# A change to a kernel

A Trainium2 kernel in raw Bass. Each change is traced through the code before it is run; then its result is given, and at the end why.

## The inputs

From the reference program:

~~~python
D_MODEL = 1024
BATCH = 1
SEQ = 128
DEPTH = 2
DEC_BATCH = 1
DEC_SEQ = 256
PAST_LEN = 128
GRID_W = 64
N_EVEN = (DEPTH + 1) // 2
N_ODD = DEPTH // 2
ROPE_THETA = 10000.0
Q_BLOCK = 128
EPS = 1e-6
DN_ALPHA = (2 * DEPTH) ** 0.25
DN_BETA = (8 * DEPTH) ** -0.25
H_A = 4
D_A = 64
H_B = 8
B_NOPE = 64
B_ROPE = 32
B_V = 64
B_QRANK = 256
B_KVRANK = 128
H_C = 8
G_C = 2
D_C = 64
H_D = 8
D_D = 64
NA_ROWS = 8
NA_COLS = 16
PEER_HEADS = 8
PEER_KEYS = 128
PEER_EXPERTS = PEER_KEYS * PEER_KEYS
PEER_DKEY = 256
PEER_TOPK = 16
PEER_CHUNK = 128
EVEN_SIZES = (H_A * 2 * D_A, H_A * 2 * D_A, H_A * 2 * D_A, B_QRANK, B_KVRANK, B_ROPE)
ODD_SIZES = (H_C * D_C, G_C * D_C, G_C * D_C, H_D * D_D, H_D * D_D, H_D * D_D)
EVEN_IN = 3 * H_A * 2 * D_A + B_QRANK + B_KVRANK + B_ROPE
ODD_IN = H_C * D_C + 2 * G_C * D_C + 3 * H_D * D_D
EVEN_MIX = H_A * 2 * D_A + H_B * B_V
ODD_MIX = H_C * D_C + H_D * D_D
kernel_name = 'hybrid_diffusion_prefix_step'
~~~

The reference program's inputs, by name, type and shape:

~~~text
x_prompt: float32 [1, 128, 1024]
x_sample: float32 [1, 256, 1024]
cache_a_k: float32 [1, 1, 128, 4, 2, 64]
cache_a_v: float32 [1, 1, 128, 4, 128]
cache_b_ckv: float32 [1, 1, 128, 128]
cache_b_kr: float32 [1, 1, 128, 32]
cache_c_k: float32 [1, 1, 128, 2, 64]
cache_c_v: float32 [1, 1, 128, 2, 64]
cache_d_k: float32 [1, 1, 128, 8, 64]
cache_d_v: float32 [1, 1, 128, 8, 64]
c: float32 [1, 1024]
c_ctx: float32 [1024]
w_mod: float32 [2, 1024, 6144]
b_mod: float32 [2, 6144]
ln1_g: float32 [2, 1024]
ln1_b: float32 [2, 1024]
ln2_g: float32 [2, 1024]
ln2_b: float32 [2, 1024]
ev_w_in: float32 [1, 1024, 1952]
ev_lam_q1: float32 [1, 64]
ev_lam_k1: float32 [1, 64]
ev_lam_q2: float32 [1, 64]
ev_lam_k2: float32 [1, 64]
ev_g_sub: float32 [1, 128]
ev_g_cq: float32 [1, 256]
ev_w_uq: float32 [1, 256, 768]
ev_g_ckv: float32 [1, 128]
ev_w_ukv: float32 [1, 128, 1024]
ev_w_out: float32 [1, 1024, 1024]
od_w_in: float32 [1, 1024, 2304]
od_g_qn: float32 [1, 64]
od_g_kn: float32 [1, 64]
od_rpb: float32 [1, 8, 15, 31]
od_w_out: float32 [1, 1024, 1024]
pk_w_q: float32 [2, 1024, 2048]
pk_k1: float32 [2, 128, 128]
pk_k2: float32 [2, 128, 128]
pk_u: float32 [2, 16384, 1024]
pk_v: float32 [2, 16384, 1024]
~~~

## The kernel

This version passes the check below. Parts that the changes do not touch are left out, as marked.

~~~python
from contextlib import ExitStack
import concourse.bass as bass
from concourse import mybir
F32 = mybir.dt.float32
U32 = mybir.dt.uint32
F32R = mybir.dt.float32r
F16 = mybir.dt.float16
ALU = mybir.AluOpType
ACT = mybir.ActivationFunctionType
AX = mybir.AxisListType
P = 128
D = 1024
KC = D // P
NT = 3
TOK = NT * P
# ... lines 16 to 20 left out
RING = 4
HEADS = 8
TOPK = 16
KEYS = 128
# ... lines 25 to 35 stand in the diff
IN_W = (1952, 2304)
MODS = LAYERS * 6 * KC
MOD_N = MODS * P
MOD_FIRST = 4
MOD_STAGES = {"mod_b": (4, 8), "mod_c": (12, 6), "mod_d": (18, 6)}
MOD_BATCHES = ((0, 16), (16, 56), (72, 24))
C_ID, C_IOTA, C_ONES, C_N = 0, 128, 256, 384
# ... lines 43 to 49 left out
A_VR = A_KR + 4 * 768
A_CA = A_VR + 4 * 512
A_CB = A_CA + 2 * 512
A_QT = A_CB + 256
A_KT = A_QT + 8 * TOK
A_P = A_KT + 8 * 512
A_PT = A_P + 2 * TOK
A_TMP = A_PT + 2 * TOK
A_TAB = A_TMP + 2048
A_MROW = A_TAB + T_N
# ... lines 60 to 66 stand in the diff
Q_TV = Q_IF + NT * 16 * 16
Q_TP = Q_TV + NT * 128
Q_AB = Q_TP + NT * 128
Q_ABF = Q_AB + 2 * NT * 128
Q_EQ = Q_ABF + 2 * NT * 128
Q_ID = Q_EQ + 2048
# ... lines 73 to 96 stand in the diff
    **dict.fromkeys(("gt_ps", "gt_evicted"), [4, 4, 4, 4]),
    **dict.fromkeys(("h_act", "xhi_act", "xlo_dve", "xlo_pool"), [3, 3, 3, 3]),
    **dict.fromkeys(("var", "std", "factors", "centred", "scaled"), [3, 3, 3, 3]),
    **dict.fromkeys(("qk_ps",), [16, 16, 10, 16]),
# ... lines 101 to 110 stand in the diff
    **dict.fromkeys(("s_ready",), [12, 12]),
    **dict.fromkeys(("pr_evicted",), [12, 15]),
    **dict.fromkeys(("o_turned", "oT_hi", "oT_ready"), [6, 6]),
    **dict.fromkeys(("it_ready", "pick_ps"), [3, 3]),
# ... lines 115 to 117 left out
def since(name, n):
    return sum(SIGNALS[name][:n])
def build(nc, a):
    ctx = ExitStack()
    with ctx:
        sems = {}
        def sem(name):
            if name not in sems:
                sems[name] = ctx.enter_context(nc.semaphore(name))
            return sems[name]
# ... lines 128 to 139 stand in the diff
        mod = sb("mod", MODS * 2)
        bmod = sb("bmod", MODS)
        cT = sb("cT", 16)
        cs = sb("cs", 16)
# ... lines 144 to 152 left out
        ss = sb("ss", 32)
        ss2 = sb("ss2", 32)
        ps = ctx.enter_context(nc.psum_tensor("ps", [P, 8, 512], F32))
        def ar(off, n):
            return arena[:, off:off + n]
        uq_w, ukv_w, ckvT = ar(A_KT, 1536), ar(A_KT + 1536, 1024), ar(A_KT + 2560, 512)
        cqT = ar(A_P, 2 * TOK)
        ident = const[:, C_ID:C_ID + 128]
# ... lines 161 to 167 stand in the diff
        def gate_room(n):
            return ar(Q_GT if n % 2 else A_GT, 2 * D).rearrange("p (c d) -> p c d", c=2)
        def norm_room(n):
            return ar(Q_LN if n % 2 else A_LN, 2 * D)
# ... lines 172 to 175 left out
        def f32(x):
            return x.bitcast(F32)
        slot = [ring[:, n * 1024:(n + 1) * 1024] for n in range(RING)]
        slot_hi = [ring_hi[:, n * 1024:(n + 1) * 1024] for n in range(RING)]
        slot_lo = [ring_lo[:, n * 1024:(n + 1) * 1024] for n in range(RING)]
        GL = ar(Q_GL, GLS * STOK).rearrange("p (s t) -> p s t", s=GLS)
        SW = ar(Q_SW, STOK)
        HP = ar(Q_HP, D)
        HSEL, GATEP, WSEL = (ar(Q_SEL + P * i, P) for i in range(3))
# ... lines 185 to 192 stand in the diff
        VR = ar(A_VR, 4 * 512).rearrange("p (b n) -> p b n", b=4)
        CA = ar(A_CA, 1024).rearrange("p (j n) -> p j n", j=2)
        CB = ar(A_CB, 256)
        QT = ar(A_QT, 8 * TOK).rearrange("p (j t) -> p j t", j=8)
# ... lines 197 to 202 left out
                return PR[:, t, c:c + n]
            return QR[:, t, c - 512:c - 512 + n] if l == 0 else PR[:, t, c + 256:c + 256 + n]
# ... lines 205 to 212 stand in the diff
        start, size, total = {}, {}, 0
        for l in range(LAYERS):
# ... lines 215 to 219 left out
        def turn_of(c):
            return c // RING + 1
# ... lines 222 to 228 stand in the diff
            split_turns.append(counts[c % RING])
        def split_turn(c):
            return split_turns[c]
        def u_chunk(l, b):
            c0 = start["uv", l]
# ... lines 234 to 240 stand in the diff
            return sem(f"slot_loaded{pos}")
        def wait_loaded(engine, c):
            engine.wait_ge(loaded(c % RING), 16 * (turn_of(c) + MOD_FIRST))
# ... lines 244 to 248 left out
        def mod_used(pos):
            return sem(f"mod_used{pos}")
        def hi_done(pos):
            return sem(f"slot_hi{pos}")
        def lo_done(pos):
            return sem(f"slot_lo{pos}")
        def used(pos):
            return sem(f"slot_used{pos}")
# ... lines 257 to 301 left out
        def _(sp):
            def load(c, src):
                pos = c % RING
                if c - RING in raw:
                    sp.wait_ge(used(pos), turn_of(c - RING))
                else:
                    sp.wait_ge(lo_done(pos), split_turn(c - RING))
                sp.dma_start(slot[pos], src).then_inc(loaded(pos), 16)
            def stream(stage, src, first=0, last=None):
                for c in range(first, src.shape[0] if last is None else last):
                    g = start[stage] + c
                    if g < RING:
                        sp.wait_ge(mod_used(g), MOD_FIRST)
                        sp.dma_start(slot[g], src[c]).then_inc(loaded(g), 16)
                    else:
                        load(g, src[c])
            def position_bias(n):
                r, h = n // HEADS, n % HEADS
                if n == 0:
                    sp.wait_ge(sem("skew"), 16)
# ... lines 322 to 324 left out
                sp.dma_start(dst, src).then_inc(sem("bias_in"), 16)
            for g in range(MOD_FIRST):
                for s in range(RING):
                    if g:
                        sp.wait_ge(mod_used(s), g)
                    sp.dma_start(slot[s], a["w_mod"][g * RING + s]).then_inc(loaded(s), 16)
            for l in range(LAYERS):
                stream(("in", l), a[f"w_in{l}"])
                for stage in (("mod_b", "mod_c"), ("mod_d",))[l]:
                    first, groups = MOD_STAGES[stage]
# ... lines 335 to 342 left out
                u, v = a["u"][l], a["v"][l]
                def store(b):
# ... lines 345 to 371 stand in the diff
        def _(pool):
            pool.dma_start(cT[:, :], a["cT"]).then_inc(sem("cT_in"), 16)
# ... lines 374 to 381 left out
            def store(dst, src, name):
                pool.dma_start(dst, src).then_inc(sem(name), 16)
            def low(c):
                pos = c % RING
                pool.wait_ge(hi_done(pos), split_turn(c))
                pool.tensor_tensor(slot_lo[pos], slot[pos], f32(slot_hi[pos]), ALU.subtract
                                   ).then_inc(lo_done(pos), 1)
            def split(first, last):
                for c in range(first, min(last, total)):
                    if c not in raw:
                        low(c)
            def ahead(stage, first=0, last=None):
                split(start[stage] + first + RING, start[stage] + (size[stage] if last is None else last) + RING)
            def features(n):
# ... lines 396 to 402 stand in the diff
                               ).then_inc(sem("ln_in"), 16)
            def norm_bias(n, t):
                pool.wait_ge(sem("scaled"), since("scaled", n) + t + 1)
                pool.tensor_tensor(Xv[:, t, :], Xv[:, t, :], norm_room(n)[:, D:2 * D], ALU.add
                                   ).then_inc(sem(f"x_ready{n + 1}"), 1)
            def gather(l, r):
                if r >= ROWS:
                    pool.wait_ge(sem("row_used"), since("row_used", l) + r - ROWS + 1)
                where, table = (ROWU, a["u_rows"]) if r < P else (ROWV, a["v_rows"])
                k = r % P
                pool.indirect_dma_start(row[r % ROWS], None, table, bass.IndirectOffsetOnAxis(where[:, k:k + 1], axis=0)
                                        ).then_inc(sem(f"row_in{r % ROWS}"), 16)
# ... lines 415 to 436 stand in the diff
            split(0, RING)
            for l in range(LAYERS):
# ... lines 439 to 465 left out
                if l == 0:
                    pool.dma_start(skew,
                                   a["rpb"].unsqueeze(1).to_broadcast([120, 64, 127])).then_inc(sem("skew"), 16)
# ... lines 469 to 476 left out
                first = start["q", l]
# ... lines 478 to 493 left out
        def _(pe):
            mm = pe.matmul
# ... lines 496 to 539 left out
            def gate(n, c, q, bank):
                pe.wait_ge(sem("diag"), since("diag", n) + c + 1)
                mm(ps[:, bank, :], ones, diag_room(n, c)[:, 512 * q:512 * q + 512], start=True, stop=True
                   ).then_inc(sem("gt_ps"), 1)
            def project(stage, width, columns, between=None):
                groups = (width + 511) // 512
                def share(g, q, t):
                    n = min(512, width - 512 * g)
                    pos = (start[stage] + 4 * g + q) % RING
# ... lines 549 to 583 left out
                pe.wait_ge(sem("xlo_dve"), since("xlo_dve", n) + t + 1)
                pe.wait_ge(sem("xlo_pool"), since("xlo_pool", n) + t + 1)
            def columns_of(c, out, first=0):
                pos = c % RING
                pe.wait_ge(lo_done(pos), split_turn(c))
                for k in range(KC):
                    r = slice(P * k, P * k + P)
                    ins = parts(out, (slot_hi[pos][:, r], slot_lo[pos][:, r]), (xh[:, k, first:], xl[:, k, first:]),
                                k == 0, k == KC - 1)
                ins.then_inc(used(pos), 1)
            def attention(l, g, mods=None):
                d, nk, kmap, _ = group(l, g)
# ... lines 596 to 612 left out
                for i in range(N + 3):
                    if i < N:
                        j, t = JOBS[i]
                        k0, kn = (0, P) if t == 0 else (P, TOK)
# ... lines 617 to 642 left out
            def latent():
# ... lines 644 to 667 left out
                for b in range(4):
                    for q in range(2):
                        pe.wait_ge(sem("up_ready"), n - 3)
                        mm(ps[:, 4 + n % 4, :], ckvT[:, P * b:P * b + P], ukv_w[:, 512 * q:512 * q + 512],
                           start=True, stop=True).then_inc(sem("up_ps"), 1)
                        n += 1
# ... lines 674 to 680 stand in the diff
                for c in range(17):
                    if c < 16:
# ... lines 683 to 697 left out
            def picks(l):
                pe.wait_ge(sem("s_ready"), since("s_ready", l) + 12)
# ... lines 700 to 775 stand in the diff
                n = 2 * l
# ... lines 777 to 807 left out
                project(("out", l), D, lambda t: pe.wait_ge(sem("oT_ready"), since("oT_ready", l) + 2 * t + 2),
# ... lines 809 to 815 left out
        def _(act):
            fn = act.activation
# ... lines 818 to 837 left out
            fn(lam[:, 2:4], lam[:, 0:2], ACT.Exp).then_inc(sem("lam_exp"), 1)
            def high(c):
                pos = c % RING
                wait_loaded(act, c)
                fn(slot_hi[pos], slot[pos], ACT.Copy).then_inc(hi_done(pos), 1)
            def done(c):
                act.wait_ge(used(c % RING), turn_of(c))
# ... lines 845 to 852 left out
            def features(n):
# ... lines 854 to 857 left out
                for t in range(NT):
# ... lines 859 to 870 stand in the diff
                   ).then_inc(sem("gt_evicted"), 1)
            def attention(l, g, mods=None):
                d, nk, kmap, scale = group(l, g)
                for n in range(1, 8 + nk, 2):
                    act.wait_ge(sem("qk_ps"), since("qk_ps", 2 * l + g) + n + 1)
                    if n < 8:
                        fn(QT[0:d, n, :], ps[0:d, 6 + n % 2, 0:TOK], ACT.Copy).then_inc(sem("qkT_act"), 1)
                        if (l, g) == (1, 0):
                            done(start["in", l] + size["in", l] - 4 + n // 2)
                    else:
                        fn(KT[0:d, n - 8, :], ps[0:d, 6 + n % 2, :], ACT.Copy).then_inc(sem("qkT_act"), 1)
                N = len(JOBS)
                biased = l == 1 and g == 1
                for i in range(N + 2):
                    if i < N:
                        j, t = JOBS[i]
                        kn = P if t == 0 else TOK
# ... lines 888 to 894 left out
                    if i >= 2:
                        m = i - 2
                        j, t = JOBS[m]
                        kn = P if t == 0 else TOK
# ... lines 899 to 901 left out
                        fn(PT[:, m % 2, 0:kn], ps[:, 2 + m % 2, 0:kn], ACT.Copy).then_inc(sem("pT_ready"), 1)
# ... lines 903 to 906 left out
            def root(dst, src, scale, wait, done, pieces=1):
                act.wait_ge(sem(wait), pieces)
                fn(dst, src, ACT.Sqrt, scale=scale, bias=epsc).then_inc(sem(done), 1)
            def queries(l):
                for q in range(2):
                    act.wait_ge(sem("hp_ps"), since("hp_ps", l) + q + 1)
                    fn(HP[:, 512 * q:512 * q + 512], ps[:, 4 + q, :], ACT.Copy).then_inc(sem("hp_ready"), 1)
                for c in range(17):
                    if c < 16:
                        g = start["q", l] + c
                        act.wait_ge(used(g % RING), turn_of(g))
                        if c >= 2:
                            act.wait_ge(sem("s_ps"), since("s_ps", l) + c - 1)
                        fn(ar(Q_QS, 2 * TOK)[:, TOK * (c % 2):TOK * (c % 2) + TOK], ps[:, 6 + c % 2, 0:TOK],
                           ACT.Copy).then_inc(sem("qs_ready"), 1)
                        done(g)
                    if c >= 1 and c % 4 == 0:
                        cg = c // 4 - 1
                        act.wait_ge(sem("s_ps"), since("s_ps", l) + 4 * cg + 4)
                        for t in range(NT):
                            o = Q_S + t * 2048 + 512 * cg
# ... lines 928 to 961 stand in the diff
                        exponents(1, P, STOK)
# ... lines 963 to 995 stand in the diff
            def deviation(n, t):
                act.wait_ge(sem("var"), since("var", n) + t + 1)
                fn(rstd[:, t:t + 1], mv[:, 2 * t + 1:2 * t + 2], ACT.Sqrt, bias=epsc).then_inc(sem("std"), 1)
# ... lines 999 to 1003 left out
            for l in range(LAYERS):
                n = 2 * l
                features(n)
                for g in range((IN_W[l] + 511) // 512):
# ... lines 1008 to 1012 left out
                    for t in range(NT):
                        if last and t < NT - 1:
                            act.wait_ge(sem("rows_ps"), since("rows_ps", n) + t + 1)
                        elif last:
                            c = start["in", l] + 4 * g + 3
                            act.wait_ge(used(c % RING), turn_of(c))
# ... lines 1019 to 1079 left out
        def _(dve):
            linked = [0]
            def link(ins):
                linked[0] += 1
                ins.then_inc(sem("dve_link"), 1)
                dve.wait_ge(sem("dve_link"), linked[0])
            tt, ts, stt = dve.tensor_tensor, dve.tensor_scalar, dve.scalar_tensor_tensor
# ... lines 1087 to 1119 left out
            def features(n):
                l, w = n // 2, n % 2
                if n:
                    dve.wait_ge(sem(f"state{(n - 1) // 2}"), 64)
                for t in range(NT):
# ... lines 1125 to 1136 stand in the diff
                    tt(diag_room(n, c).rearrange("p (k n) -> p k n", k=KC),
                       ident.unsqueeze(1).to_broadcast([P, KC, P]),
                       modv[:, l, 3 * w + 2, :, c:c + 1].to_broadcast([P, KC, P]), ALU.mult
                       ).then_inc(sem("diag"), 1)
            def out_columns(l):
                for b in range(6):
# ... lines 1143 to 1145 left out
                    tt(xl[:, 4 * q:4 * q + 4, r], ps[:, b, :].rearrange("p (k n) -> p k n", k=4),
                       f32(xh[:, 4 * q:4 * q + 4, r]), ALU.subtract).then_inc(sem("oT_ready"), 1)
            def norm(n):
# ... lines 1149 to 1153 left out
                def residual(t):
                    sampled = n % 2 == 0 or t > 0
                    if n % 2:
                        if t:
                            c = v_chunk(n // 2, KEYS - 1)
                            dve.wait_ge(used(c % RING), turn_of(c))
                    else:
                        c = start["out", n // 2]
                        if t == 0:
                            dve.wait_ge(used((c + 3) % RING), turn_of(c + 3))
                        if t < NT - 1:
                            dve.wait_ge(sem("rows_ps"), since("rows_ps", n + 1) + t + 1)
                        else:
                            dve.wait_ge(used((c + 7) % RING), turn_of(c + 7))
# ... lines 1168 to 1197 left out
            def rope(x, heads, half, cosv, sinv, done=None):
                tmp = TMP[:, 0:heads * 2 * half].rearrange("p (h n) -> p h n", h=heads)
                def over(v):
                    return v.unsqueeze(1).to_broadcast([P, heads, v.shape[-1]])
# ... lines 1202 to 1280 left out
            def attention(l, g):
                d, nk, kmap, scale = group(l, g)
# ... lines 1283 to 1297 left out
                for i in range(N + 3):
                    m = i - 3
                    if i < N:
                        j, t = JOBS[i]
                        kn = P if t == 0 else TOK
# ... lines 1303 to 1319 left out
                    if m >= 0:
                        j, t = JOBS[m]
                        c0, dv = out_cols(l, g, j)
# ... lines 1323 to 1339 left out
            def retrieve(l):
# ... lines 1341 to 1385 left out
                def pairs(first, last):
                    r, n = P * first, P * (last - first)
                    pos = ar(Q_TP + r, n).bitcast(U32)
# ... lines 1389 to 1412 left out
                first, second = ar(Q_ID, P), ar(Q_ID + NT * P, P)
# ... lines 1414 to 1417 left out
                dve.tensor_copy(ss[:, 24:25], ss[:, 0:1]).then_inc(sem("p_rows"), 1)
                winners(1, NT)
                gates(0, 0, 1, GATEP)
# ... lines 1421 to 1462 stand in the diff
                    row_in(k)
                    dve.tensor_tensor_reduce(row[k % ROWS], row[k % ROWS], HP, 1.0, 0.0, ALU.mult, ALU.add,
                                             HSEL[:, k:k + 1]).then_inc(sem("row_used"), 1)
# ... lines 1466 to 1468 left out
                def accumulate(k):
                    row_in(P + k)
                    x = row[(P + k) % ROWS]
                    if k:
                        dve.wait_ge(sem("row_used"), at["row_used"] + P + k)
# ... lines 1474 to 1518 stand in the diff
            for l in range(LAYERS):
                n = 2 * l
# ... lines 1521 to 1532 left out
def kernel(**inputs):
# ... lines 1534 to 1563 left out
    c0 = np.clip(qc - 8, 0, 48)
# ... lines 1565 to 1613 left out
~~~

## The check

Each version is built for the chip and then run in the instruction-level simulator with its race detector on. The run must end, and the outputs must be finite and agree with the reference within bounds. A version can fail by a data race, a semaphore race, a deadlock, NaN or inf, wrong values, a read of memory that it has not written, or a refusal by the build. The simulator fills memory that was never written with NaN and refuses most reads of bytes that still belong to an earlier tile. The race detector takes semaphore waits and drains, with what follows from them, as order. Queue order serves between TensorE's matmuls and transposes, except in the row-tile case below; on another engine it does not order a compute instruction's write after an earlier compute instruction's read, whatever the distance. It also counts as data races, when nothing orders them, two engines on one PSUM bank and 32-partition quadrant, reads included; two matmuls from different row tiles of one tiling mode into one bank and quadrant; and two Pool instructions in which different Q7 cores both read or both write the same 16 partitions, the cores being counted from each operand's start partition. A wait on an engine's compute instruction covers its earlier compute instructions. Most reads of SBUF or PSUM bytes last written under another tensor's name are refused, padding included.

## Change 1, to the kernel above

~~~diff
--- before.py
+++ after.py
@@ -25,11 +25,10 @@
 STOK = TOK - P
 QUARTER = 32
 PIECE = 8
-PAIRS = STOK // PIECE
-G_N = QUARTER * STOK
+PIECES = STOK // PIECE
 SPILL = 64
 PLAIN = 36
-HF_ROW = 3
+BUILT = 62
 ROWS = 6
 GLS = 4
 G_SCALE = 16384.0
@@ -60,7 +59,10 @@
 A_MCOL = A_MROW + 512
 A_N = A_MCOL + 512
 A_BIAS, A_SC = A_QR, A_QR + 4096
-Q_S = 0
+SLAB = 44096
+Q_G = SLAB - KEYS * STOK
+S_HI = 29760
+Q_S = Q_G
 Q_V = Q_S + NT * 16 * 128
 Q_I = Q_V + NT * 16 * 16
 Q_IF = Q_I + NT * 16 * 16
@@ -73,24 +75,25 @@
 Q_QS = Q_ID + 3 * NT * 128
 Q_W32 = Q_QS
 Q_KEYS = Q_QS + 2 * TOK
-assert A_CA <= Q_KEYS and Q_KEYS + 2 * KEYS <= A_QT
-Q_OA = 2 * G_N
+assert Q_KEYS + 2 * KEYS <= A_TAB and A_N <= S_HI
 OA_N = KEYS * PIECE // 2
-OB_N = QUARTER * PIECE
+Q_HFS = 0
+Q_HP = Q_HFS + KC * STOK
+Q_GL = Q_HP + D
+Q_SEL = Q_GL + GLS * STOK
+Q_ROWS = Q_SEL + 5 * P
+Q_HFP = Q_ROWS
+Q_OA = Q_ROWS
 Q_OB = Q_OA + 2 * OA_N
-Q_E2 = Q_OB + 2 * OB_N * 2
-Q_IOT = Q_E2 + OB_N
-Q_IT = Q_IOT + OA_N
-Q_SW = Q_IT + 2 * STOK
-Q_GL = Q_SW + STOK
-Q_HP = Q_GL + GLS * STOK
-Q_SEL = Q_HP + D
-Q_IOE = Q_SEL + 5 * P
-Q_ROWS = Q_IOE + KEYS // 2
-assert Q_KEYS + 2 * KEYS <= Q_OA
-ARENA = max(A_N, Q_ROWS + ROWS * D)
+Q_E2 = Q_OB + 4 * OA_N
+Q_IOT = Q_E2 + 2 * OA_N
+Q_IOE = Q_IOT + OA_N
+Q_IT = Q_IOE + KEYS // 2
+Q_LO = Q_IT + 3 * STOK // 2
+Q_SW = Q_LO + STOK
+assert Q_SW + STOK <= Q_G and Q_ROWS + ROWS * D <= Q_G
 A_GT, A_LN, A_DIAG, A_WORK = A_QT, A_KT, A_P, A_QT + 2 * D
-Q_GT, Q_LN, Q_DIAG, Q_WORK = 3 * D, 5 * D, 7 * D, Q_OA
+Q_GT, Q_LN, Q_DIAG, Q_WORK = Q_G, Q_G + 2 * D, Q_G + 4 * D, Q_G + 5 * D
 SIGNALS = {
     **dict.fromkeys(("h_turned",), [6, 6, 6, 6]),
     **dict.fromkeys(("diag",), [2, 2, 2, 2]),
@@ -101,10 +104,9 @@
     **dict.fromkeys(("qkT_dve", "qkT_act"), [8, 8, 5, 8]),
     **dict.fromkeys(("sc_ps", "p_ready", "pT_ready", "pT_ps", "o_ps", "o_ready", "mx"), [24, 24, 24, 24]),
     **dict.fromkeys(("rows_ps",), [2, 2, 2, 2]),
-    **dict.fromkeys(("g_ps", "g_ready", "oh_ready", "e2_ready"), [3 * PAIRS, 3 * PAIRS]),
+    **dict.fromkeys(("g_ps", "g_ready", "oh_ready", "e2_ready", "lo_ready"), [PIECES, PIECES]),
     **dict.fromkeys(("gelu", "w_ready"), [128, 128]),
     **dict.fromkeys(("row_used",), [256, 256]),
-    **dict.fromkeys(("summed",), [128, 128]),
     **dict.fromkeys(("hp_ps", "hp_ready"), [2, 2]),
     **dict.fromkeys(("p_rows", "p_dots", "p_gelu"), [1, 1]),
     **dict.fromkeys(("s_ps", "qs_ready"), [16, 16]),
@@ -128,12 +130,17 @@
         def sb(name, n):
             return ctx.enter_context(nc.sbuf_tensor(name, [P, n], F32))
         ring = sb("ring", RING * 1024)
-        arena = sb("arena", ARENA)
+        slab_at = nc.sbuf_base
+        arena = sb("arena", SLAB)
         X = sb("x", 3 * D)
         def sbr(name, n):
             return ctx.enter_context(nc.sbuf_tensor(name, [P, n], F32R))
-        ring_hi, ring_lo = sbr("ring_hi", RING * 1024), sbr("ring_lo", RING * 1024)
-        x_hi, x_lo = sbr("x_hi", KC * TOK), sbr("x_lo", KC * TOK)
+        def in_slab(name, first, n):
+            return nc.alloc_sbuf_tensor_at(name, [P, n], F32R, offset=slab_at + 4 * first)
+        ring_hi, ring_lo = (in_slab(name, S_HI + RING * 1024 * i, RING * 1024) for i, name in
+                            enumerate(("ring_hi", "ring_lo")))
+        x_hi, x_lo = (in_slab(name, S_HI + 2 * RING * 1024 + KC * TOK * i, KC * TOK) for i, name in
+                      enumerate(("x_hi", "x_lo")))
         cs_parts = sbr("silu_parts", KC * 4 + P)
         const = sb("const", C_N)
         rows = sb("rows", R_N)
@@ -161,7 +168,13 @@
         iota = const[:, C_IOTA:C_IOTA + 128]
         ones = const[:, C_ONES:C_ONES + 128]
         Xv = X[:, :].rearrange("p (t d) -> p t d", t=NT)
-        HFS = [ar(at, KC * TOK).rearrange("p (k t) -> p k t", k=KC) for at in (0, Q_ROWS + HF_ROW * D)]
+        HF = ar(0, KC * TOK).rearrange("p (k t) -> p k t", k=KC)
+        HFS = ar(Q_HFS, KC * STOK).rearrange("p (k t) -> p k t", k=KC)
+        HFP = ar(Q_HFP, KC * P).rearrange("p (k t) -> p k t", k=KC)
+        def modulated(n, k, kn, t):
+            if n % 2 == 0:
+                return HF[:, k:kn, P * t:P * t + P]
+            return HFS[:, k:kn, P * t - P:P * t] if t else HFP[:, k:kn, :]
         xh = x_hi[:, :].rearrange("p (k t) -> p k t", k=KC)
         xl = x_lo[:, :].rearrange("p (k t) -> p k t", k=KC)
         modv = mod[:, :].rearrange("p (c l j k) -> p l j k c", c=2, l=LAYERS, j=6)
@@ -185,8 +198,11 @@
         ROWU, ROWV = (ar(Q_SEL + P * i, P).bitcast(U32) for i in (3, 4))
         row = [ar(Q_ROWS + D * i, D) for i in range(ROWS)]
         OA = ar(Q_OA, 2 * OA_N).bitcast(F16).rearrange("p (b e t) -> p b e t", b=2, e=KEYS)
-        OB = ar(Q_OB, 4 * OB_N).bitcast(F16).rearrange("p (b j x) -> p b j x", b=2, j=2)
-        E2 = ar(Q_E2, OB_N).bitcast(F16)
+        OB = ar(Q_OB, 4 * OA_N).bitcast(F16).rearrange("p (b j t e) -> p b j t e", b=2, j=2, t=PIECE)
+        E2 = ar(Q_E2, 2 * OA_N).bitcast(F16).rearrange("p (b t e) -> p b t e", b=2, t=PIECE)
+        IOE = ar(Q_IOE, KEYS // 2).bitcast(F16)
+        LO32 = ar(Q_LO, STOK)
+        G = ar(Q_G, KEYS * STOK).rearrange("p (e t) -> p e t", e=KEYS)
         PR = ar(A_PR, 3 * 2304).rearrange("p (t n) -> p t n", t=NT)
         QR = ar(A_QR, 3 * 768).rearrange("p (t n) -> p t n", t=NT)
         KR = ar(A_KR, 4 * 768).rearrange("p (b h n) -> p b h n", b=4, h=8)
@@ -205,8 +221,7 @@
         BIAS = ar(A_BIAS, 4096).rearrange("p (t h n) -> p t h n", t=2, h=8)
         SC = ar(A_SC, 2 * TOK).rearrange("p (j t) -> p j t", j=2)
         IOT = ar(Q_IOT, OA_N).bitcast(F16).rearrange("p (e t) -> p e t", e=KEYS)
-        IOE = ar(Q_IOE, KEYS // 2).bitcast(F16)
-        IT16 = ar(Q_IT, 2 * STOK).bitcast(F16).rearrange("p (q t) -> p q t", q=4)
+        IT16 = ar(Q_IT, 3 * STOK // 2).bitcast(F16).rearrange("p (q t) -> p q t", q=3)
         MROW = ar(A_MROW, 512)
         ktab = ar(Q_KEYS, 2 * KEYS)
         lq = lambda j: ar(A_TMP + 256 + 64 * j, 64)
@@ -222,7 +237,7 @@
         raw = set()
         for l in range(LAYERS):
             c0 = start["uv", l]
-            raw.update(range(c0, c0 + PLAIN), range(c0 + SPILL, c0 + 2 * SPILL), range(c0 + 130, c0 + 256, 2), (c0 + 255,))
+            raw.update(range(c0, c0 + 2 * KEYS))
         split_turns, counts = [], [0] * RING
         for c in range(total):
             counts[c % RING] += c not in raw
@@ -234,7 +249,12 @@
             return c0 + b if b < SPILL else c0 + 128 if b == SPILL else c0 + 129 + 2 * (b - SPILL - 1)
         def v_chunk(l, b):
             c0 = start["uv", l]
-            return c0 + SPILL + b if b < SPILL else c0 + 255 if b == KEYS - 1 else c0 + 130 + 2 * (b - SPILL)
+            return c0 + SPILL + (b + GLS) % SPILL if b < SPILL else c0 + 255 if b == KEYS - 1 else c0 + 130 + 2 * (b - SPILL)
+        def pieces_of(b):
+            def due(b):
+                return PIECES * min(b, BUILT - PLAIN) // (BUILT - PLAIN)
+            return range(due(b - PLAIN), due(b - PLAIN + 1))
+        MIDDLE = [(b - GLS) % SPILL for b in range(SPILL)]
         def row_turn(l, r):
             return l * len(range(r % ROWS, 2 * P, ROWS)) + r // ROWS + 1
         def loaded(pos):
@@ -345,27 +365,21 @@
                     sp.wait_ge(sem("gelu"), since("gelu", l) + b + 1)
                     sp.dma_start(gl_dram[b], GL[:, b % GLS, :]).then_inc(sem(f"gl_stored{b % GLS}"), 16)
                 def fetch(b):
-                    if b < GLS:
-                        sp.wait_ge(sem(f"gl_stored{b}"), 16 * (SPILL // GLS) * (l + 1))
-                    else:
-                        c = v_chunk(l, b - GLS)
-                        sp.wait_ge(used(c % RING), turn_of(c))
+                    sp.wait_ge(sem(f"gl_stored{b % GLS}"), 16 * (SPILL // GLS - 1) * (l + 1))
                     sp.dma_start(GL[:, b % GLS, :], gl_dram[b]).then_inc(sem(f"gl_loaded{b % GLS}"), 16)
                 src_of = {u_chunk(l, b): u[b] for b in range(KEYS)}
                 src_of.update({v_chunk(l, b): v[b] for b in range(KEYS)})
                 c0 = start["uv", l]
-                for c in range(c0, c0 + 8):
+                for c in range(c0, c0 + RING):
                     load(c, src_of[c])
                 for b in range(SPILL):
-                    store(b)
-                    if b + 8 < SPILL + RING:
-                        load(c0 + b + 8, src_of[c0 + b + 8])
-                for b in range(GLS):
-                    fetch(b)
-                for b in range(SPILL):
-                    if b + GLS < SPILL:
-                        fetch(b + GLS)
-                    load(c0 + b + 68, src_of[c0 + b + 68])
+                    load(c0 + b + RING, src_of[c0 + b + RING])
+                    if b < SPILL - GLS:
+                        store(b)
+                for i in range(SPILL):
+                    load(c0 + SPILL + RING + i, src_of[c0 + SPILL + RING + i])
+                    if i < SPILL - GLS:
+                        fetch(MIDDLE[i + GLS])
                 for c in range(c0 + 132, c0 + 256):
                     load(c, src_of[c])
         @block.gpsimd
@@ -396,7 +410,7 @@
                 for t in range(NT):
                     pool.wait_ge(sem("xhi_act"), since("xhi_act", n) + t + 1)
                     r = slice(P * t, P * t + P)
-                    pool.tensor_tensor(xl[:, 4:8, r], HFS[n % 2][:, 4:8, r], f32(xh[:, 4:8, r]), ALU.subtract
+                    pool.tensor_tensor(xl[:, 4:8, r], modulated(n, 4, 8, t), f32(xh[:, 4:8, r]), ALU.subtract
                                        ).then_inc(sem("xlo_pool"), 1)
             def norm_rows(n):
                 pool.dma_start(norm_room(n), a["ln"][n:n + 1, :].rearrange("a n -> (a n)").partition_broadcast(P)
@@ -415,22 +429,10 @@
             def experts(l):
                 c0 = start["uv", l]
                 pool.wait_ge(sem("p_rows"), l + 1)
-                for r in range(HF_ROW):
-                    gather(l, r)
-                for b in range(PLAIN, PLAIN + RING):
-                    low(c0 + b)
-                pool.wait_ge(used((c0 + PLAIN - 1) % RING), turn_of(c0 + PLAIN - 1))
-                for r in range(HF_ROW, ROWS):
-                    gather(l, r)
-                r = ROWS
-                for b in range(PLAIN + RING, SPILL):
-                    low(c0 + b)
-                    for _ in range(2 if 2 * (b - RING - PLAIN) >= PAIRS else 1):
-                        gather(l, r)
-                        r += 1
-                for r in range(r, 2 * P):
-                    if r == 216:
-                        pool.wait_ge(sem("w_ready"), since("w_ready", l) + 3 * QUARTER)
+                pool.wait_ge(sem("g_ps"), since("g_ps", l) + PIECES)
+                for r in range(2 * P):
+                    if r == 200:
+                        pool.wait_ge(sem("w_ready"), since("w_ready", l) + QUARTER)
                         norm_rows(2 * l + 1)
                     gather(l, r)
                 split(c0 + 2 * KEYS, c0 + 2 * KEYS + RING)
@@ -674,7 +676,7 @@
             def prompt_rows(l):
                 for q in range(2):
                     for k in range(4):
-                        ins = pe.transpose(ps[:, 4 + q, P * k:P * k + P], HFS[1][:, 4 * q + k, 0:P], ident)
+                        ins = pe.transpose(ps[:, 4 + q, P * k:P * k + P], HFP[:, 4 * q + k, :], ident)
                     ins.then_inc(sem("hp_ps"), 1)
             def retrieve(l):
                 pe.wait_ge(sem("keys_in"), 16 * (l + 1))
@@ -700,76 +702,60 @@
                 pe.wait_ge(sem("picked"), since("picked", l) + 1)
                 for q in range(3):
                     for t in range(1, NT):
-                        ins = pe.transpose(ps[:, 2 + q, P * t - P:P * t],
+                        ins = pe.transpose(ps[:, 3 + q, P * t - P:P * t],
                                            ar(Q_ID, 9 * 128)[:, 128 * (NT * q + t):128 * (NT * q + t) + 128], ident)
                     ins.then_inc(sem("pick_ps"), 1)
             def experts(l):
-                at = {name: since(name, l) for name in ("gelu", "w_ready", "g_ps", "g_ready", "oh_ready")}
+                at = {name: since(name, l) for name in ("gelu", "w_ready", "g_ready", "oh_ready", "lo_ready")}
                 def build(p):
                     pe.wait_ge(sem("oh_ready"), at["oh_ready"] + p + 1)
-                    if p < PAIRS:
-                        bank, width = p % 2, 2 * QUARTER
-                        if p >= 2:
-                            pe.wait_ge(sem("g_ready"), at["g_ready"] + p - 1)
-                    else:
-                        bank, width = 7, QUARTER
-                        pe.wait_ge(sem("g_ready"), at["g_ready"] + p)
-                    ob = OB[:, p % 2, :, 0:width * PIECE].rearrange("p j (t e) -> p j t e", e=width)
+                    pe.wait_ge(sem("lo_ready"), at["lo_ready"] + p + 1)
+                    if p >= 2:
+                        pe.wait_ge(sem("g_ready"), at["g_ready"] + p - 1)
                     for t in range(PIECE):
                         for j in range(2):
-                            ins = mm(ps[:, bank, width * t:width * t + width], OA[:, p % 2, :, t], ob[:, j, t, :],
-                                     start=(j == 0), stop=(j == 1))
+                            ins = mm(ps[:, 2 * (p % 2) + t // 4, P * (t % 4):P * (t % 4) + P], OA[:, p % 2, :, t],
+                                     OB[:, p % 2, j, t, :], start=(j == 0), stop=(j == 1))
                     ins.then_inc(sem("g_ps"), 1)
-                def hidden(b, bank):
+                def hidden(b):
                     if b >= 2:
                         pe.wait_ge(sem("gelu"), at["gelu"] + b - 1)
-                    if b >= PLAIN:
-                        columns_of(u_chunk(l, b), ps[:, bank, 0:STOK], P)
-                        return
                     c = u_chunk(l, b)
                     wait_loaded(pe, c)
                     for k in range(KC):
-                        ins = mm(ps[:, bank, 0:STOK], slot[c % RING][:, P * k:P * k + P], HFS[1][:, k, P:],
+                        ins = mm(ps[:, 6 + b % 2, 0:STOK], slot[c % RING][:, P * k:P * k + P], HFS[:, k, :],
                                  start=(k == 0), stop=(k == KC - 1))
                     ins.then_inc(used(c % RING), 1)
                 def outer(b):
                     c = v_chunk(l, b)
                     wait_loaded(pe, c)
-                    pe.wait_ge(sem("w_ready"), at["w_ready"] + b + 1)
+                    pe.wait_ge(sem("w_ready"), at["w_ready"] + (b + 1 if b >= SPILL else MIDDLE.index(b) + 1))
                     for t in range(1, NT):
                         for q in range(2):
                             ins = mm(ps[:, t + 3 * q, :], GL[:, b % GLS, P * t - P:P * t],
-                                     slot[c % RING][:, 512 * q:512 * q + 512], start=(b == 0), stop=(b == KEYS - 1),
+                                     slot[c % RING][:, 512 * q:512 * q + 512], start=(b == MIDDLE[0]), stop=(b == KEYS - 1),
                                      skip_group_check=True)
                     ins.then_inc(used(c % RING), 1)
                 for b in range(PLAIN):
-                    hidden(b, 6 + b % 2)
+                    hidden(b)
                 picks(l)
                 for b in range(PLAIN, SPILL):
-                    hidden(b, 6 + b % 2)
-                    if 2 * (b - PLAIN) < PAIRS:
-                        build(2 * (b - PLAIN))
-                        build(2 * (b - PLAIN) + 1)
+                    hidden(b)
+                    for p in pieces_of(b):
+                        build(p)
                 pe.wait_ge(sem("it_ready"), since("it_ready", l) + 3)
-                pe.wait_ge(sem("g_ready"), at["g_ready"] + PAIRS)
-                pe.wait_ge(sem("gelu"), at["gelu"] + SPILL)
-                for b in range(SPILL):
-                    if b >= QUARTER:
-                        build(PAIRS + b - QUARTER)
+                pe.wait_ge(sem("g_ready"), at["g_ready"] + PIECES)
+                for b in MIDDLE:
                     outer(b)
-                hidden(SPILL, 6)
+                hidden(SPILL)
                 for b in range(SPILL, KEYS):
                     if b + 1 < KEYS:
-                        hidden(b + 1, 6 - 6 * ((b + 1) % 2))
-                    if b < SPILL + QUARTER:
-                        build(2 * PAIRS + b - SPILL)
+                        hidden(b + 1)
                     m = b - KEYS + 4
                     if m >= 0:
-                        if m == 0:
-                            pe.wait_ge(sem("g_ready"), at["g_ready"] + 3 * PAIRS)
-                        else:
+                        if m:
                             pe.wait_ge(sem("gt_evicted"), since("gt_evicted", 2 * l + 1) + m)
-                        gate(2 * l + 1, m // 2, m % 2, 7)
+                        gate(2 * l + 1, m // 2, m % 2, 0)
                     outer(b)
             pe.wait_ge(sem("const_in"), 16)
             for l in range(LAYERS):
@@ -859,12 +845,12 @@
                     r = slice(P * t, P * t + P)
                     act.wait_ge(sem("h_turned"), since("h_turned", n) + 2 * t + 2)
                     for k in range(4):
-                        ins = fn(HFS[w][:, 4 + k, r], ps[:, 2 * t + 1, P * k:P * k + P], ACT.Identity,
+                        ins = fn(modulated(n, 4 + k, 5 + k, t)[:, 0, :], ps[:, 2 * t + 1, P * k:P * k + P], ACT.Identity,
                                  scale=modv[:, l, 3 * w + 1, 4 + k, COND[t]:COND[t] + 1],
                                  bias=modv[:, l, 3 * w, 4 + k, COND[t]:COND[t] + 1])
                     ins.then_inc(sem("h_act"), 1)
                     act.wait_ge(sem("h_act"), since("h_act", n) + t + 1)
-                    fn(xh[:, 4:8, r], HFS[w][:, 4:8, r], ACT.Copy).then_inc(sem("xhi_act"), 1)
+                    fn(xh[:, 4:8, r], modulated(n, 4, 8, t), ACT.Copy).then_inc(sem("xhi_act"), 1)
             def gate_row(n, m, bank):
                 act.wait_ge(sem("gt_ps"), since("gt_ps", n) + m + 1)
                 fn(gate_room(n)[:, m // 2, 512 * (m % 2):512 * (m % 2) + 512], ps[:, bank, :], ACT.Copy
@@ -928,34 +914,36 @@
                             fn(ar(o, 512), ps[:, t + 3 * (cg % 2), :], ACT.Copy
                                ).then_inc(sem("s_ready"), 1)
             def experts(l):
-                at = {name: since(name, l) for name in ("gelu", "w_ready", "g_ps", "g_ready")}
-                def gelu(b, bank):
+                at = {name: since(name, l) for name in ("g_ps", "e2_ready")}
+                def gelu(b):
                     c = u_chunk(l, b)
                     act.wait_ge(used(c % RING), turn_of(c))
                     if GLS <= b < SPILL:
-                        act.wait_ge(sem(f"gl_stored{b % GLS}"), 16 * (SPILL // GLS * l + b // GLS))
+                        act.wait_ge(sem(f"gl_stored{b % GLS}"), 16 * ((SPILL // GLS - 1) * l + b // GLS))
                     if b >= SPILL:
-                        c = v_chunk(l, b - GLS)
+                        c = start["uv", l] + 2 * SPILL - GLS + b - SPILL if b < SPILL + GLS else v_chunk(l, b - GLS)
                         act.wait_ge(used(c % RING), turn_of(c))
-                    fn(GL[:, b % GLS, :], ps[:, bank, 0:STOK], ACT.Gelu).then_inc(sem("gelu"), 1)
+                    fn(GL[:, b % GLS, :], ps[:, 6 + b % 2, 0:STOK], ACT.Gelu).then_inc(sem("gelu"), 1)
+                def low_products(p):
+                    act.wait_ge(sem("e2_ready"), at["e2_ready"] + p + 1)
+                    if p >= 2:
+                        act.wait_ge(sem("g_ps"), at["g_ps"] + p - 1)
+                    for t in range(PIECE):
+                        col = PIECE * p + t
+                        ins = fn(OB[:, p % 2, 1, t, :], E2[:, p % 2, t, :], ACT.Copy, scale=LO32[:, col:col + 1])
+                    ins.then_inc(sem("lo_ready"), 1)
                 def part(p):
                     act.wait_ge(sem("g_ps"), at["g_ps"] + p + 1)
-                    if p < PAIRS:
-                        bank, width, half = p % 2, 2 * QUARTER, 0
-                    else:
-                        bank, width, half = 7, QUARTER, p // PAIRS - 1
-                    gv = ar(G_N * half, width * STOK).rearrange("p (e t) -> p e t", e=width)
-                    col = PIECE * (p % PAIRS)
-                    fn(gv[:, :, col:col + PIECE],
-                       ps[:, bank, 0:PIECE * width].rearrange("p (t e) -> p e t", t=PIECE), ACT.Copy
-                       ).then_inc(sem("g_ready"), 1)
+                    for h in range(2):
+                        col = PIECE * p + 4 * h
+                        ins = fn(G[:, :, col:col + 4],
+                                 ps[:, 2 * (p % 2) + h, :].rearrange("p (t e) -> p e t", t=4), ACT.Copy)
+                    ins.then_inc(sem("g_ready"), 1)
                 def exponents(i, first, n):
                     act.wait_ge(sem("tv_ready"), since("tv_ready", l) + i + 1)
                     fn(ar(Q_TV + first, n), ar(Q_TV + first, n), ACT.Exp).then_inc(sem("tv_exp"), 1)
                 for b in range(SPILL):
-                    gelu(b, 6 + b % 2)
-                    if PLAIN <= b + RING < SPILL:
-                        high(u_chunk(l, b + RING))
+                    gelu(b)
                     if b == 12:
                         exponents(0, 0, P)
                     if b == 29:
@@ -963,33 +951,25 @@
                     if b == PLAIN - 1:
                         for q in range(3):
                             act.wait_ge(sem("pick_ps"), since("pick_ps", l) + q + 1)
-                            fn(IT16[:, q, :] if q < 2 else SW, ps[:, 2 + q, 0:STOK], ACT.Copy,
+                            fn(IT16[:, q, :] if q < 2 else SW, ps[:, 3 + q, 0:STOK], ACT.Copy,
                                scale=1.0 if q < 2 else G_SCALE).then_inc(sem("it_ready"), 1)
-                    if 0 <= 2 * (b - PLAIN) < PAIRS:
-                        part(2 * (b - PLAIN))
-                        part(2 * (b - PLAIN) + 1)
-                act.wait_ge(sem("w_ready"), at["w_ready"] + QUARTER)
-                for b in range(QUARTER, SPILL):
-                    part(PAIRS + b - QUARTER)
-                    if b == SPILL - 2:
-                        high(u_chunk(l, SPILL))
-                high(u_chunk(l, SPILL + 1))
-                gelu(SPILL, 6)
-                high(u_chunk(l, SPILL + 2))
-                act.wait_ge(sem("w_ready"), at["w_ready"] + 2 * QUARTER)
+                        low_products(0)
+                    if b >= PLAIN:
+                        for p in pieces_of(b):
+                            if p + 1 < PIECES:
+                                low_products(p + 1)
+                            part(p)
                 for b in range(SPILL, KEYS):
+                    if b == SPILL:
+                        gelu(b)
                     if b + 1 < KEYS:
-                        gelu(b + 1, 6 - 6 * ((b + 1) % 2))
-                    if b + 3 < KEYS:
-                        high(u_chunk(l, b + 3))
-                    if b < SPILL + QUARTER:
-                        part(2 * PAIRS + b - SPILL)
-                    if b == SPILL:
+                        gelu(b + 1)
+                    if b == SPILL + 18:
                         act.wait_ge(sem("p_dots"), l + 1)
                         fn(WSEL, HSEL, ACT.Gelu).then_inc(sem("p_gelu"), 1)
                     m = b - KEYS + 4
                     if m >= 0:
-                        gate_row(2 * l + 1, m, 7)
+                        gate_row(2 * l + 1, m, 0)
                 for c in range(start["uv", l] + 2 * KEYS - RING, start["uv", l] + 2 * KEYS):
                     done(c)
             epsc = lam[:, 5:6]
@@ -1125,12 +1105,12 @@
                     r = slice(P * t, P * t + P)
                     dve.wait_ge(sem("h_turned"), since("h_turned", n) + 2 * t + 1)
                     for k in range(4):
-                        ins = ts(HFS[w][:, k, r], ps[:, 2 * t, P * k:P * k + P],
+                        ins = ts(modulated(n, k, k + 1, t)[:, 0, :], ps[:, 2 * t, P * k:P * k + P],
                                  modv[:, l, 3 * w + 1, k, COND[t]:COND[t] + 1],
                                  modv[:, l, 3 * w, k, COND[t]:COND[t] + 1], ALU.mult, ALU.add)
                     link(ins)
-                    link(dve.tensor_copy(xh[:, 0:4, r], HFS[w][:, 0:4, r]))
-                    tt(xl[:, 0:4, r], HFS[w][:, 0:4, r], f32(xh[:, 0:4, r]), ALU.subtract).then_inc(sem("xlo_dve"), 1)
+                    link(dve.tensor_copy(xh[:, 0:4, r], modulated(n, 0, 4, t)))
+                    tt(xl[:, 0:4, r], modulated(n, 0, 4, t), f32(xh[:, 0:4, r]), ALU.subtract).then_inc(sem("xlo_dve"), 1)
             def diagonals(n):
                 l, w = n // 2, n % 2
                 for c in range(2):
@@ -1421,42 +1401,31 @@
                 pairs(1, NT)
                 gates(1, 1, NT, ar(Q_ID + 7 * P, STOK)).then_inc(sem("picked"), 1)
             def experts(l):
-                at = {name: since(name, l) for name in ("gelu", "w_ready", "g_ps", "oh_ready", "e2_ready", "row_used",
-                                                         "summed")}
+                at = {name: since(name, l) for name in ("gelu", "w_ready", "g_ps", "lo_ready", "e2_ready", "row_used")}
                 dve.wait_ge(sem("it_ready"), since("it_ready", l) + 3)
                 link(dve.tensor_copy(IT16[:, 2, :], SW))
-                link(tt(IT16[:, 3, :], SW, IT16[:, 2, :], ALU.subtract))
+                link(tt(LO32, SW, IT16[:, 2, :], ALU.subtract))
                 def one_hots(p):
-                    width = 2 * QUARTER if p < PAIRS else QUARTER
-                    e0 = 0 if p < PAIRS else QUARTER * (p // PAIRS + 1)
-                    col = PIECE * (p % PAIRS)
-                    def it(q, n):
-                        return IT16[:, q, col:col + PIECE].unsqueeze(2).to_broadcast([P, PIECE, n])
-                    ob = OB[:, p % 2, :, 0:width * PIECE].rearrange("p j (t e) -> p j t e", e=width)
-                    e2 = E2[:, 0:width * PIECE].rearrange("p (t e) -> p t e", e=width)
-                    if p:
-                        dve.wait_ge(sem("oh_ready"), at["oh_ready"] + p)
-                    tt(e2, it(1, width), IOE[:, e0:e0 + width].unsqueeze(1).to_broadcast([P, PIECE, width]), ALU.is_equal
+                    col = slice(PIECE * p, PIECE * p + PIECE)
+                    def over(q):
+                        return IT16[:, q, col].unsqueeze(2).to_broadcast([P, PIECE, KEYS])
+                    if p >= 2:
+                        dve.wait_ge(sem("lo_ready"), at["lo_ready"] + p - 1)
+                    tt(E2[:, p % 2], over(1), IOE.unsqueeze(1).to_broadcast([P, PIECE, KEYS]), ALU.is_equal
                        ).then_inc(sem("e2_ready"), 1)
                     if p >= 2:
                         dve.wait_ge(sem("g_ps"), at["g_ps"] + p - 1)
-                    tt(OA[:, p % 2], IT16[:, 0, col:col + PIECE].unsqueeze(1).to_broadcast([P, KEYS, PIECE]), IOT[:, :, :],
+                    tt(OA[:, p % 2], IT16[:, 0, col].unsqueeze(1).to_broadcast([P, KEYS, PIECE]), IOT[:, :, :],
                        ALU.is_equal)
                     dve.wait_ge(sem("e2_ready"), at["e2_ready"] + p + 1)
-                    tt(ob[:, 0], e2, it(2, width), ALU.mult)
-                    tt(ob[:, 1], e2, it(3, width), ALU.mult).then_inc(sem("oh_ready"), 1)
+                    tt(OB[:, p % 2, 0], E2[:, p % 2], over(2), ALU.mult).then_inc(sem("oh_ready"), 1)
                 def product(b):
-                    if b < SPILL:
-                        dve.wait_ge(sem(f"gl_loaded{b % GLS}"), 16 * (SPILL // GLS * l + b // GLS + 1))
+                    if b < SPILL - GLS:
+                        dve.wait_ge(sem(f"gl_loaded{b % GLS}"), 16 * ((SPILL // GLS - 1) * l + b // GLS + 1))
                     else:
                         dve.wait_ge(sem("gelu"), at["gelu"] + b + 1)
                     w = GL[:, b % GLS, :]
-                    g0 = (0, 1, 0, 1)[b // QUARTER] * G_N + STOK * (b % QUARTER)
-                    stt(w, w, 1.0 / G_SCALE, ar(g0, STOK), ALU.mult, ALU.mult).then_inc(sem("w_ready"), 1)
-                def low(c):
-                    pos = c % RING
-                    dve.wait_ge(hi_done(pos), split_turn(c))
-                    tt(slot_lo[pos], slot[pos], f32(slot_hi[pos]), ALU.subtract).then_inc(lo_done(pos), 1)
+                    stt(w, w, 1.0 / G_SCALE, G[:, b, :], ALU.mult, ALU.mult).then_inc(sem("w_ready"), 1)
                 def row_in(r):
                     dve.wait_ge(sem(f"row_in{r % ROWS}"), 16 * row_turn(l, r))
                 def dot(k):
@@ -1474,45 +1443,31 @@
                         stt(HP, x, WSEL[:, k:k + 1], HP, ALU.mult, ALU.add).then_inc(sem("row_used"), 1)
                     else:
                         ts(HP, x, WSEL[:, 0:1], None, ALU.mult).then_inc(sem("row_used"), 1)
-                dots = 0
-                for b in range(PLAIN, SPILL):
-                    more = 2 * (b - PLAIN) < PAIRS
-                    if more:
-                        one_hots(2 * (b - PLAIN))
-                        one_hots(2 * (b - PLAIN) + 1)
-                    for _ in range(1 if more else 2):
+                for p in range(PIECES):
+                    one_hots(p)
+                dve.wait_ge(sem("g_ready"), since("g_ready", l) + PIECES)
+                dots, sums = 0, 0
+                product(MIDDLE[0])
+                for i in range(SPILL):
+                    if i + 1 < SPILL:
+                        product(MIDDLE[i + 1])
+                    while dots < 83 * (i + 1) // SPILL:
                         dot(dots)
                         dots += 1
-                early = dots
-                dve.wait_ge(sem("g_ready"), since("g_ready", l) + PAIRS)
-                product(0)
-                for b in range(SPILL):
-                    if b + 1 < SPILL:
-                        product(b + 1)
-                    if b + 1 >= QUARTER:
-                        one_hots(PAIRS + b + 1 - QUARTER)
-                    while dots < early + (P - early) * (b + 1) // SPILL:
-                        dot(dots)
-                        dots += 1
-                dve.wait_ge(sem("row_used"), at["row_used"] + P)
-                dve.tensor_copy(ss[:, 25:26], HSEL[:, P - 1:P]).then_inc(sem("p_dots"), 1)
-                for b in (SPILL, SPILL + 1):
-                    low(u_chunk(l, b))
-                dve.wait_ge(sem("g_ready"), since("g_ready", l) + 2 * PAIRS)
-                sums = 0
                 for b in range(SPILL, KEYS):
-                    if b == SPILL + QUARTER:
-                        dve.wait_ge(sem("g_ready"), since("g_ready", l) + 3 * PAIRS)
                     product(b)
-                    if b + 2 < KEYS:
-                        low(u_chunk(l, b + 2))
-                    if b + 1 < SPILL + QUARTER:
-                        one_hots(2 * PAIRS + b + 1 - SPILL)
                     if b == SPILL + QUARTER:
                         diagonals(2 * l + 1)
-                    if b == SPILL + 1:
+                    for _ in range(3):
+                        if dots < P:
+                            dot(dots)
+                            dots += 1
+                            if dots == P:
+                                dve.wait_ge(sem("row_used"), at["row_used"] + P)
+                                dve.tensor_copy(ss[:, 25:26], HSEL[:, P - 1:P]).then_inc(sem("p_dots"), 1)
+                    if b == SPILL + 19:
                         weigh()
-                    while b >= SPILL + 1 and sums < P and 62 * sums < P * (b - SPILL):
+                    while b >= SPILL + 19 and sums < P and 43 * sums < P * (b - SPILL - 18):
                         accumulate(sums)
                         sums += 1
                 dve.wait_ge(sem("row_used"), at["row_used"] + 2 * P)
~~~

### Trace

1. Hunks in order.
- Constants: SLAB 44096, Q_G, S_HI and new Q_ offsets. G becomes one [128 keys × 256] block.
- SIGNALS: `g_ps`, `g_ready`, `oh_ready`, `e2_ready`, `lo_ready` are 32 each; `summed` goes.
- Tensors: `ring_hi`, `ring_lo`, `x_hi`, `x_lo` are placed inside the slab.
- Views: HF, HFS, HFP, OB, E2, LO32, G, IT16 (3 rows).
- `raw` covers all uv chunks. `v_chunk` is rotated by GLS; `pieces_of` and `MIDDLE` are new.
- SP: 60 stores and 60 fetches, new load order.
- Pool: gathers wait for all of `g_ps`.
- PE: build in banks 0-3, picks in 3-5, hidden in 6/7, gate in bank 0.
- ACT: `low_products`, `part`, gelu waits.
- DVE: one-hots, product order, dot and sum schedule.

2. Space. Q_G = 44096 - 32768 = 11328. S_HI + 8192 + 6144 = 44096, so the four tensors end exactly at the slab end. Low area: HFS 0, HP 2048, GL 3072, SEL 4096, ROWS/HFP/OA 4736, OB 5760, E2 7808, IOT 8832, IOE 9344, IT 9408, LO 9792, SW 10048..10304. Rows end at 10880. Both are below 11328. OB needs 4096 fp16 = 2048 words, which it has. Q_KEYS = 26048, end 26304. The base of the A_ layout is left out, so its asserts cannot be summed. If A_N equals S_HI, the former arena plus the four tensors took the same 44096 words.

3. Aliasing of G. Row e is at 11328 + 256e. `ring_hi` covers rows 72..87, `ring_lo` 88..103, `x_hi` 104..115, `x_lo` 116..127. Could `part(0)` overwrite operands still in use? It waits `g_ps`, which follows PE's earlier query matmuls, and those waited on the split producers. All 128×256 words of G are written under `arena` before `g_ready` reaches 32, so no product reads another name's bytes. Afterwards `high` of chunk c0+256 comes through `done(c0+252)`. That chunk is v 125, and `outer(125)` waited for its `w_ready`, so the products of rows 72..103 are finished. Pool's `low` follows `hi_done`. The alias is closed.

4. Chunk order. MIDDLE = 60,61,62,63,0,...,59. `v_chunk(60)` = c0+64, `v_chunk(0)` = c0+68, `v_chunk(59)` = c0+127. SP loads c0..3, then 4..67, then 68..131, then 132..255, with no gap. PE order at the join is 128, 129, 130 (outer 64), 131, 132; at the end it is 252, 253, 254, 255. `used` therefore counts in chunk order.

5. GL slots. Stores cover b = 0..59, 15 per slot. Gelu(60) waits 16*(15l+15), so store(56) is done. Blocks 60..63 stay in place, and `product(60)` waits `gelu` 61. Does fetch(0) destroy block 60? The load of c0+68 first waits for `outer(60)` through `used`. Product(0) waits `gl_loaded0` 16*(15l+1), and product(56) waits 16*(15l+15). Gelu(64) waits c0+124 = v 56, slot 0; gelu(67) waits c0+127 = v 59; gelu(68) waits `v_chunk(64)`. All match.

6. Pieces. `due` gives piece 0 at b=36 and pieces 30,31 at b=61. ACT runs `low_products(0)` at b=35, then `low_products(p+1)`, `part(p)`. Low(p+1) needs e2 p+1, whose DVE wait needs only low(p-1) and, just before, build(p-2). Build(p) needs one-hots p, low p and part(p-2). No cycle appears for p = 0, 1, 15 or 31.

7. E2 reuse on DVE. The write of E2 for p waits only on low(p-2), but DVE itself read that buffer for `OB[...,0]` at p-2. Queue order does not order that write. However, `one_hots(p-1)` waited for `e2_ready` at p, an instruction after the p-2 multiply, and such a wait covers earlier ones. This is ordered. OA and OB rewrites wait `g_ps` p-1. LO32 is linked before `e2_ready`, so ACT sees it.

8. PSUM. Picks use 3,4,5; the s evictions end before them by `s_ready` 12. Build(1) on banks 2,3 waits `oh_ready`, which follows `it_ready` 3, so ACT has read the picks. Outer uses 1,2,4,5 after `g_ready` 32. Its first block is 60 = MIDDLE[0] with `start`. Build groups share a bank, but each start/stop pair ends before the next start; the Trainium skill's PSUM page says a start clears bits, not data. Gate uses bank 0, free after `g_ready` 32, then waits `gt_evicted` m. Hidden(b) waits gelu(b-2) on its own bank.

9. Gathers overwrite OA..SW. Pool waits `g_ps` 32, which follows every `oh_ready` and `lo_ready`, hence every reader. HFP was read by `prompt_rows` before.

10. Norm rooms inside G. LN covers rows 8..15; pool waits `w_ready` 32, i.e. blocks 60..63, 0..27. Diagonals at b=96 write rows 16 upward: product(96) waited gelu(96), which waited outer(92), so DVE's old reads are covered. Does the second diagonal overlap WORK at Q_G+5D? `diag_room` is left out. The former Q_DIAG = 7D with a contiguous second room would have clobbered live G rows 97..99, so a second room directly after it is unlikely.

11. Dots and sums. 83 dots are made by block 63. The remaining 45 at three per block end at b=78. ACT waits `p_dots` at b=82 after gelu(83), and `weigh` follows at b=83. Sums: 43*127 = 5461 < 128*43 at b=125, so all 128 run. Pool's wait at r=200 cannot block the first 32 products.

12. Operands. `ACT.Copy` takes a [P,1] fp32 scale and fp16 SBUF in and out. The ScalarE page allows a per-partition scale. Plain fp32 matmuls replace the split ones, which loses no precision. The keys DMA to 26048, the mask loads and the IOT/IOE writers are left out.

13. Weighing. The riskiest new access is G over `ring_hi`..`x_lo`; it is closed before by the `g_ps` wait and after by `outer`'s `w_ready` wait. What remains open is placement by `alloc_sbuf_tensor_at` and the unseen timing of the keys and mask loads. No printed line leads to a failure, so a pass is forecast.

Verdict before the run: it passes the check (chance of passing: 68 in 100).

### Result

The version passed the check. It also gave the right result on a Trainium2 chip.

## Why change 1 passed

A near version failed with a data race:

~~~text
PsumBankConflict: PSUM bank conflict (core 0): Activation READ(ps) and the earlier PE WRITE(ps) both use PSUM bank 4, partitions 0-31, and nothing orders them: the earlier instruction is PE instruction #1916 and engine Activation is only synchronized with PE instructions through #1914.
Prior Instruction I-6878 :  PE Matmult out=[dt.float32@ps_set+2432:[[4096, 128], [1, 128]]] in=[dt.float32@const_set:[[384, 128], [1, 128]], dt.float32@arena_set+24768:[[44096, 128], [1, 128]]] start_tensor_calc=True stop_tensor_calc=True is_transpose=True tile_size=(128, 128) tile_position=(0, 0)  update:S[pick_ps]++1
[cut]
~~~

From that version to this one:

~~~diff
--- before.py
+++ after.py
@@ -703,6 +703,5 @@
                 for q in range(3):
                     for t in range(1, NT):
-                        at = STOK * (q % 2) + P * t - P
-                        ins = pe.transpose(ps[:, 4 + q // 2, at:at + P],
+                        ins = pe.transpose(ps[:, 3 + q, P * t - P:P * t],
                                            ar(Q_ID, 9 * 128)[:, 128 * (NT * q + t):128 * (NT * q + t) + 128], ident)
                     ins.then_inc(sem("pick_ps"), 1)
@@ -953,6 +952,5 @@
                         for q in range(3):
                             act.wait_ge(sem("pick_ps"), since("pick_ps", l) + q + 1)
-                            at_q = STOK * (q % 2)
-                            fn(IT16[:, q, :] if q < 2 else SW, ps[:, 4 + q // 2, at_q:at_q + STOK], ACT.Copy,
+                            fn(IT16[:, q, :] if q < 2 else SW, ps[:, 3 + q, 0:STOK], ACT.Copy,
                                scale=1.0 if q < 2 else G_SCALE).then_inc(sem("it_ready"), 1)
                         low_products(0)
~~~

The easiest place to break is the handover of the three pick transposes. PE issues q = 0, 1, 2 without waiting for ACT, while ACT starts copying q as soon as `pick_ps` reaches q + 1. ACT may therefore read pick q while PE writes pick q + 1. That is safe only if they use different banks. The Trainium skill's PSUM page says a PE write and a ScalarE read in one bank and quadrant collide even at disjoint columns.

Here `ps[:, 3 + q, P * t - P:P * t]` gives the picks banks 3, 4 and 5, and ACT reads `ps[:, 3 + q, 0:STOK]`. The near version used `4 + q // 2`, so q = 0 and q = 1 shared bank 4. Its message names the PE write at `ps` +2432 = 4·512 + 384, which is q = 1, t = 2. The source +24768 is Q_ID + 640, the same transpose. ACT was synchronized only through #1914, which is likely the end of q = 0, so its read of q = 0 had no order against #1916.

Bank 3 is free at both ends. `picks` follows `s_ready` 12. Build 1, the first on banks 2 and 3, waits for `oh_ready`, whose DVE producer first waits for all three `it_ready`.

The trace in hindsight. The forecast was right. Step 11 misnames a block: the 83 dots are complete at middle index 63, which is block 59, while block 63 is the fourth in `MIDDLE`. Step 8 comes closest to the deciding point: it puts the picks in banks 3, 4 and 5 and closes bank 3 against the score evictions and build 1. It never asks whether ACT's copy of q overlaps PE's transpose of q + 1, the hazard of the near version. Step 3 leaves out that Q_S now equals Q_G, so G also covers the score and pick scratch. Step 10 guesses at `diag_room`, steps 2 and 12 name left-out lines, and step 13 leaves the slab placement open. The passes settle placement, diagonal overlap and key loads for the tested run.

To carry over. When PE fills several PSUM results in a row and ACT drains each on its own increment, check that the result being written never shares a bank and quadrant with the one being read, even at disjoint columns.
